# A change to a kernel

A Trainium2 kernel in raw Bass for eight cores. Each change is traced through the code before it is run; then its result is given, and at the end why.

## The inputs

From the reference program:

~~~python
D_MODEL = 1024
BATCH = 32
SEQ = 2048
DEPTH = 1
N_HEADS = 16
N_KV_HEADS = 4
HEAD_DIM = 64
D_ATTN = N_HEADS * HEAD_DIM
D_KV = N_KV_HEADS * HEAD_DIM
WINDOW = 128
BLOCK = 128
KSPAN = BLOCK + 2 * WINDOW
NEG_INF = -1e30
D_CONV = D_MODEL
CONV_WIDTH = 3
N_EXPERTS = 16
CAPACITY_FACTOR = 2
D_FF_EXPERT = 2048
DEEPNORM_ALPHA = (2.0 * DEPTH) ** 0.25
DEEPNORM_BETA = (8.0 * DEPTH) ** -0.25
LN_EPS = 1e-5
IN_SPLITS = (D_ATTN, D_KV, D_KV, D_CONV, D_CONV, D_CONV, D_MODEL, D_MODEL)
D_IN = sum(IN_SPLITS)
SPLIT_IDX = [int(c) for c in np.cumsum(IN_SPLITS)[:-1]]
def setup_inputs(seed: int = 0) -> dict:
    key = jax.random.key(seed)
    ks = jax.random.split(key, 18)
    f32 = jnp.float32
    nrm = lambda k, s: jax.random.normal(k, s, f32)
    L = DEPTH
    col_scale = np.ones((D_IN,), np.float32)
    col_scale[D_ATTN + D_KV:D_ATTN + 2 * D_KV] = DEEPNORM_BETA
    w_in = nrm(ks[3], (L, D_MODEL, D_IN)) * (D_MODEL ** -0.5) * jnp.asarray(col_scale)
    return {
        "x": nrm(ks[0], (BATCH, SEQ, D_MODEL)),
        "ln0_g": 1.0 + 0.02 * nrm(ks[1], (D_MODEL,)),
        "ln0_b": 0.02 * nrm(ks[2], (D_MODEL,)),
        "w_in": w_in,
        "conv_w": nrm(ks[4], (L, CONV_WIDTH, D_CONV)) * (CONV_WIDTH ** -0.5),
        "attn_sink": 0.5 * nrm(ks[5], (L, N_HEADS)),
        "w_attn_o": nrm(ks[6], (L, D_ATTN, D_MODEL)) * (D_ATTN ** -0.5) * DEEPNORM_BETA,
        "w_conv_o": nrm(ks[7], (L, D_CONV, D_MODEL)) * (D_CONV ** -0.5) * DEEPNORM_BETA,
        "w_out": nrm(ks[8], (L, D_MODEL, D_MODEL)) * (D_MODEL ** -0.5) * DEEPNORM_BETA,
        "ln1_g": 1.0 + 0.02 * nrm(ks[9], (L, D_MODEL)),
        "ln1_b": 0.02 * nrm(ks[10], (L, D_MODEL)),
        "w_router": nrm(ks[11], (L, D_MODEL, N_EXPERTS)) * (D_MODEL ** -0.5),
        "w_gate": nrm(ks[12], (L, N_EXPERTS, D_MODEL, D_FF_EXPERT)) * (D_MODEL ** -0.5),
        "w_up": nrm(ks[13], (L, N_EXPERTS, D_MODEL, D_FF_EXPERT)) * (D_MODEL ** -0.5),
        "w_down": nrm(ks[14], (L, N_EXPERTS, D_FF_EXPERT, D_MODEL)) * (D_FF_EXPERT ** -0.5) * DEEPNORM_BETA,
        "ln2_g": 1.0 + 0.02 * nrm(ks[15], (L, D_MODEL)),
        "ln2_b": 0.02 * nrm(ks[16], (L, D_MODEL)),
    }
~~~

## The kernel

This version passes the check below. Parts that the changes do not touch are left out, as marked.

~~~python
import numpy as np
import concourse.bass as bass
import concourse.mybir as mybir
from contextlib import ExitStack
from concourse.bass_utils import run_bass_kernel_spmd
F32 = mybir.dt.float32
BF16 = mybir.dt.bfloat16
I32 = mybir.dt.int32
U32 = mybir.dt.uint32
AF = mybir.ActivationFunctionType
ALU = mybir.AluOpType
D = 1024
SEQ = 2048
NT16 = SEQ // 128
NEXP = 16
CAP = 256
DFF = 2048
ALPHA = 2.0 ** 0.25
EPS = 1e-5
NCORES = 8
WBIG_COLS = 9728
OQ, OKV, OCONV, OE1, OE2, OWO = 0, 1024, 1536, 4608, 6656, 8704
NFS = 7
NZ = 4
HB = [(0, 7), (7, 14), (14, 16)]
def key_blocks(n):
    return [kb for kb in (n - 1, n, n + 1) if 0 <= kb < NT16]
class Program:
    def __init__(self, nseq):
        self.nseq = nseq
        self.steps = []
        self.seen = {}
        self.ordinal = {}
        self.pieces = []
        self.ring = 0
        self.ring_of = {}
        self.ring_user = {}
    def put(self, *st):
        k = st[0]
        self.seen[k] = self.seen.get(k, 0) + 1
        self.ordinal[st] = self.seen[k]
        self.steps.append(st)
        for _ in range({"q": 1, "k": 1, "v": 1, "ga": 2, "cv": 2, "gc": 2, "wo": 2}.get(k, 0)):
            self.ring_user[self.ring] = st
            self.ring_of.setdefault(st, []).append(self.ring)
            self.ring += 1
        if k == "qk":
            for kbi in range(len(key_blocks(st[2]))):
                self.ring_user[self.ring] = st + (kbi,)
                self.ring_of.setdefault(st, []).append(self.ring)
                self.ring += 1
    def at(self, *st):
        return self.ordinal[st]
def order_of_work(nseq):
    P = Program(nseq)
    npiece = nseq * 21
    state = {"issued": 0}
    def want(i):
        while state["issued"] < min(npiece + NEXP * 8 - 4, i + 3):
            P.put("wl", state["issued"])
            state["issued"] += 1
    def ln0_group(s, i):
        if i < NT16:
            P.put("ln0", s, i)
        if 1 <= i <= NT16:
            P.put("x16", s, i - 1)
            P.put("xtr", s, i - 1)
        if i + 2 < NT16 and i >= 1:
            P.put("xl", s, i + 2)
        if 2 <= i <= NT16 + 1:
            P.put("xev", s, i - 2)
    want(0)
    for t in range(3):
        P.put("xl", 0, t)
    for i in range(NT16 + 2):
        ln0_group(0, i)
    for s in range(nseq):
# ... lines 78 to 86 left out
        for t in range(NT16):
            P.put("v", s, t)
        want(p0 + 3)
        late = []
        for n in range(NT16):
            for g in range(4):
                P.put("qk", s, n, g)
                for st in late:
                    P.put(*st)
                late = [("pv", s, n, g)]
                if g == 3:
                    late.append(("on", s, n))
                    late.append(("otr", s, n))
        for st in late:
            P.put(*st)
        for c in range(8):
            want(p0 + 3 + c // 2)
            for tg in range(4):
# ... lines 105 to 120 left out
                P.put("xl", s + 1, t)
        for t in range(3):
            P.put("zl", s, t)
        for i in range(NT16 + 3):
            if i < NT16:
                P.put("wo", s, i)
            if 1 <= i <= NT16:
                P.put("x1b", s, i - 1)
                P.put("x1t", s, i - 1)
            if i + 3 < NT16:
                P.put("zl", s, i + 3)
            if 2 <= i <= NT16 + 1:
                P.put("rt", s, i - 2)
                P.put("sm", s, i - 2)
            if s + 1 < nseq:
                ln0_group(s + 1, i)
    P.put("topk")
    for j in range(2 * nseq):
        P.put("gath", 0, j)
    pi = npiece
    for e in range(NEXP - 1):
        if e + 1 < NEXP:
            for j in range(2 * nseq):
                P.put("gath", e + 1, j)
        P.put("wdl", e)
        for j in range(2 * nseq):
            P.put("xgt", e, j)
        for fg in range(4):
            want(pi)
            want(pi + 1)
            for fc in range(4):
                for so in range(0, 256 * nseq, 512):
                    P.put("gu", e, fg * 4 + fc, so)
            pi += 2
        if e == NEXP - 2:
            for i in range(4):
                P.put("wx", i)
        for j in range(2 * nseq):
            P.put("dn", e, j)
    last = NEXP - 1
    P.put("wdl", last)
    for j in range(2 * nseq):
        P.put("xgt", last, j)
    want(pi)
    want(pi + 1)
    late = []
    def one_fin():
        i = late.pop(0)
        if i % NT16 == 0:
            for m in range(NFS - 2):
                P.put("fl", i + m)
        if i % NT16 + NFS - 2 < NT16:
            P.put("fl", i + NFS - 2)
        P.put("fin", i)
        P.put("fo", i)
    for s in range(nseq):
        for f in range(16):
            P.put("gu", last, f, 256 * s)
            if f == 1 and s > 0:
                P.put("dn", last, 2 * s - 2)
                P.put("dn", last, 2 * s - 1)
            if late and f >= 8 or len(late) > 16 or (late and late[0] % 16 >= 8):
                one_fin()
        late += range(s * NT16, (s + 1) * NT16) if s + 1 < nseq else []
    P.put("dn", last, 2 * nseq - 2)
    P.put("dn", last, 2 * nseq - 1)
    late += range((nseq - 1) * NT16, nseq * NT16)
    while late:
        one_fin()
    return P
def build(nseq):
    NT = nseq * SEQ
    NJ = 2 * nseq
    NR = nseq * 16
    NG = NT // 8 // 128
    SOS = list(range(0, 256 * nseq, 512))
    nc = bass.Bass("TRN2", target_bir_lowering=False)
    P = order_of_work(nseq)
    at = P.at
    NPM = nseq * 21
    def din(name, shape, dt=F32):
        return nc.dram_tensor(name, shape, dt, kind="ExternalInput").ap()
# ... lines 203 to 215 left out
    out_d = nc.dram_tensor("out", [NT, D], F32, kind="ExternalOutput").ap()
    xn_d = nc.dram_tensor("xn_s", [NT, D], F32, kind="Internal").ap()
    x1b_d = nc.dram_tensor("x1b_s", [NT, D], BF16, kind="Internal").ap()
    acc_d = nc.dram_tensor("acc_s", [NT, D], F32, kind="Internal").ap()
    aff_d = nc.dram_tensor("aff_s", [64, SEQ], F32, kind="Internal").ap()
    ctx = ExitStack()
    with ctx:
        def sb(name, shape, dt):
            return ctx.enter_context(nc.sbuf_tensor("s_" + name, shape, dt))
        def sem(name):
            return ctx.enter_context(nc.semaphore(name))
# ... lines 227 to 233 left out
        sm_t = sb("sm", [16, 384], F32)
        gb01 = sb("gb01", [128, 4, D], F32)
        emat_t = sb("emat", [128, 6144], BF16)
        identb = sb("identb", [128, 128], BF16)
# ... lines 238 to 240 left out
        esink = sb("esink", [128, 16], F32)
# ... lines 242 to 244 left out
        mv_t = sb("mv", [128, 8, 2], F32)
        rs_t = sb("rstd", [128, 8, 2], F32)
        den_t = sb("den", [128, 2, 32], F32)
        cst_t = sb("consts", [128, 2], F32)
        ps_t = ctx.enter_context(nc.psum_tensor("p_ps", [128, 8, 512], F32))
# ... lines 250 to 255 left out
        xg = xnT_t[:, :].rearrange("p (a j d) -> p a j d", a=2, j=8)
        xgT = kv_t[:, 0:8192].rearrange("p (c t) -> p c t", c=8)
        hT = bufQ_t[:, :].rearrange("p (c t) -> p c t", c=16)
        wdv = bufY_t[:, :].rearrange("p (c n) -> p c n", c=16)
        gb2 = gb01[:, 0:2, :]
# ... lines 261 to 268 left out
        def Wf(off, n):
            return W_t[:, off:off + n]
        def Wb(off, n):
            return W_t[:, off:off + n].bitcast(BF16)
        def psb(b):
            return ps_t[:, b, :]
        def ps8b(b):
            return ps_t[:, b, :].bitcast(BF16).rearrange("p (c t) -> p c t", c=8)
        def xin(i):
            return Wf((i % 3) * 1024, 1024)
        def xn16(i):
            return bufY_t[:, (i % 2) * 1024:(i % 2 + 1) * 1024]
        def zb(i):
            return Wf(3072 + (i % NZ) * 1024, 1024)
        def x1b(i):
            return bufY_t[:, 2048 + (i % 2) * 1024:2048 + (i % 2 + 1) * 1024]
        def x1T(i):
            o = 4096 + (i % 2) * 2048
            return bufY_t[:, o:o + 2048].bitcast(F32).rearrange("p (c t) -> p c t", c=8)
        def fin(i):
            q = i % NFS
            if q == 0:
                return Wf(3072, 1024)
            if q < 3:
                return gb01[:, 1 + q, :]
            return bufQ_t[:, 8192 + (q - 3) * 2048:8192 + (q - 2) * 2048].bitcast(F32)
        def last_slot(i):
            if i < 2:
                v = xnT_t[:, i * 4096:(i + 1) * 4096]
            elif i == 2:
                v = emat_t[:, 0:4096]
            else:
                v = Wb(5120, 2048)
            return v.rearrange("p (k f) -> p k f", k=8)
        def hlast(s):
            return bufQ_t[:, (s % 2) * 4096:(s % 2 + 1) * 4096].rearrange("p (c t) -> p c t", c=16)
        def ye(i):
            return Wf(1024 + (i % 2) * 1024, 1024)
        ex = sm_t[0:16, 0:128]
        rsm = sm_t[0:16, 128:256]
        affo = sm_t[0:16, 256:384]
        names = {}
        for n in ("pe_xtr pe_q pe_k pe_v pe_qk pe_pv pe_otr pe_ga pe_cv pe_gc pe_wo pe_x1t pe_rt pe_sm pe_tk pe_xgt pe_gu pe_dn "
                  "a_const a_sq0 a_x16 a_xev a_q a_exp a_oev a_ga a_cc a_cy a_gc a_sq1 a_x1b a_x1t a_ex a_val a_xgt a_gu a_dn a_f a_self "
                  "v_mv0 v_ln0 v_k v_v v_em v_on v_ga v_u v_cy v_gc v_z v_mv1 v_ln1 v_sm v_aff v_idf v_idx v_xgt v_gu v_fmv v_fin v_self "
                  "g_const g_rs cst cstw afs tk gb2s wds").split():
            names[n] = sem(n)
        S = names
# ... lines 317 to 324 left out
        scs = [sem("sc%d" % i) for i in range(2)]
        fls = [sem("fl%d" % i) for i in range(NFS)]
        fss = [sem("fs%d" % i) for i in range(NFS)]
        blk0, blk_group = {}, []
        for st in P.steps:
            if st[0] == "qk":
                blk0[st[1:]] = len(blk_group)
                blk_group += [at(*st)] * len(key_blocks(st[2]))
        def freed(r):
            st = P.ring_user[r]
            k = st[0]
            if k == "qk":
                return S["a_exp"], blk0[st[1:4]] + st[4] + 1
            n = at(*st)
            if k in ("ga", "cv", "gc"):
                first = P.ring_of[st][0] == r
                return {"ga": (S["a_ga"], S["v_ga"]), "cv": (S["a_cc"], S["v_u"]), "gc": (S["a_gc"], S["v_gc"])}[k][0 if first else 1], n
            return {"q": S["a_q"], "k": S["v_k"], "v": S["v_v"], "wo": S["v_z"]}[k], n
# ... lines 343 to 358 left out
        def slot(p, n):
            return wsl_t[:, p % 4, 0:8 * n].rearrange("p (k f) -> p k f", k=8)
        def piece_in(p):
            return wls[p % 4], 16 * (p // 4 + 1)
        def group(e, out, pairs):
            n = len(pairs)
            ins = None
            for i, (l, r) in enumerate(pairs):
                ins = e.matmul(out, l, r, start=(i == 0), stop=(i == n - 1))
            return ins
        def pe(e):
            e.wait_ge(S["cst"], 16 * 7)
            e.wait_ge(S["cstw"], 16 * 2)
            for st in P.steps:
# ... lines 373 to 420 left out
                elif k == "pv":
# ... lines 422 to 427 left out
                        if s > 0:
                            e.wait_ge(S["a_x1t"], s * 16)
                            e.wait_ge(S["v_aff"], s * 16)
                    if g == 0 and n > 0:
                        e.wait_ge(S["v_on"], at("on", s, n - 1))
                    for r in range(4):
                        h = 4 * g + r
                        o = (h % 7) * 65
                        ins = group(e, ps_t[:, 4 + h // 7, o:o + 65],
                                    [(Wb(1536 + ((b0 + i) % 6) * 256, 256)[:, r * 128:(r + 1) * 128], vext[:, kb, g, :]) for i, kb in enumerate(kbs)])
                    ins.then_inc(S["pe_pv"], 1)
                elif k == "otr":
                    s, n = st[1:]
                    i = at(*st)
                    e.wait_ge(S["v_on"], i)
                    if n == 0:
                        e.wait_ge(S["a_xev"], (s + 1) * 16)
                    if i > 1:
# ... lines 446 to 464 left out
                elif k == "cv":
# ... lines 466 to 471 left out
                    for m, b in ((0, rr[0] % 4), (1, rr[1] % 4), (2, 4 + i % 3)):
                        if m < 2:
                            e.wait_ge(*freed(rr[m] - 4))
                        else:
                            e.wait_ge(S["v_on"], at("on", s, 15))
                            if i > 3:
                                e.wait_ge(S["v_cy"], i - 3)
                        group(e, psb(b), [(wv[:, q, m * 128:(m + 1) * 128], xnT[:, q, tsl]) for q in range(8)]).then_inc(S["pe_cv"], 1)
# ... lines 480 to 520 left out
                elif k == "xgt":
# ... lines 522 to 526 left out
                        e.wait_ge(S["a_oev"], nseq * 16)
                        e.wait_ge(S["a_val"], 1)
                        e.wait_ge(S["v_idx"], 1)
                    if i > 1:
                        e.wait_ge(S["a_xgt"], i // 2)
                        e.wait_ge(S["v_xgt"], (i - 1) // 2)
                    for c in range(8):
                        ins = e.transpose(ps8b(7)[:, c, :], xg[:, x % 2, j, c * 128:(c + 1) * 128], identb[:, :])
                    ins.then_inc(S["pe_xgt"], 1)
                elif k == "gu":
                    x, f, so = st[1:]
# ... lines 538 to 542 left out
                    e.wait_ge(S["a_xgt"], (x + 1) * NJ // 2)
                    e.wait_ge(S["v_xgt"], (x + 1) * NJ // 2)
                    for m, s_free in ((0, S["a_gu"]), (1, S["v_gu"])):
                        b = 2 * (i % 2) + m
                        if far:
                            w = (f // 4 - 2) * 2 + m
                            wv = last_slot(w)
# ... lines 550 to 552 left out
                            e.wait_ge(*piece_in(p + m))
                        if i > 2:
                            e.wait_ge(s_free, i - 2)
                        if x > 0 and f == 0 and so == 0:
                            e.wait_ge(S["a_dn"], x * NJ)
                        group(e, ps_t[:, b, 0:sn], [(wv[:, q, fc * 128:(fc + 1) * 128], xgT[:, q, so:so + sn]) for q in range(8)]
                              ).then_inc(S["pe_gu"], 1)
                elif k == "dn":
# ... lines 561 to 571 left out
                            e.wait_ge(S["v_xgt"], NEXP * NJ // 2)
                        e.wait_ge(S["v_aff"], nseq * 16)
                        e.wait_ge(S["a_x1t"], nseq * 16)
                    if i > 2:
                        e.wait_ge(S["a_dn"], i - 2)
                    if last:
                        hv = hlast(j // 2)[:, :, (j % 2) * 128:(j % 2) * 128 + 128]
# ... lines 579 to 582 left out
        def act(e):
# ... lines 584 to 586 left out
            for st in P.steps:
# ... lines 588 to 622 left out
                        if m >= 3:
                            e.wait_ge(S["v_em"], m - 2)
                        e.activation(out=Wf((m % 3) * 512, 512), in_=psb(P.ring_of[st][kbi] % 4), func=AF.Exp).then_inc(S["a_exp"], 1)
                elif k == "otr":
                    s, n = st[1:]
                    e.wait_ge(S["pe_otr"], at(*st))
                    if n == 0:
# ... lines 630 to 635 left out
                elif k == "ga" or k == "gc":
                    i = at(*st)
                    s, c, tg = st[1:]
                    e.wait_ge(S["pe_" + k], 2 * i - 1)
                    if c == 0 and tg == 0:
                        if k == "ga":
                            e.wait_ge(S["v_on"], at("on", s, 15))
                        else:
                            e.wait_ge(S["v_cy"], at("cvo", s, 7, 3))
                    if i > 2:
# ... lines 646 to 682 left out
                    if i >= 2:
                        e.wait_ge(S["pe_rt"], i - 1)
                    e.activation(out=x1T(i), in_=ps_t[:, 4:6, :].rearrange("p a (c t) -> p (a c) t", c=4), func=AF.Copy).then_inc(S["a_x1t"], 1)
                elif k == "rt":
                    s, t = st[1:]
                    i = s * 16 + t
                    e.wait_ge(S["pe_rt"], i + 1)
# ... lines 690 to 696 left out
                elif k == "xgt":
                    x, j = st[1:]
                    if j % 2 == 0:
                        e.wait_ge(S["pe_xgt"], at(*st))
                        if j == 0 and x > 0:
                            e.wait_ge(S["pe_gu"], 2 * x * 16 * len(SOS))
                        e.activation(out=xgT[:, :, j * 128:(j + 1) * 128], in_=ps8b(7), func=AF.Copy).then_inc(S["a_xgt"], 1)
                elif k == "gu":
                    x, f, so = st[1:]
                    i = at(*st)
                    sn = 512 if x < NEXP - 1 else 256
                    e.wait_ge(S["pe_gu"], 2 * i - 1)
                    if i > 2:
                        e.wait_ge(S["v_gu"], i - 2)
                    e.activation(out=Wf((i % 2) * 512, 512)[:, 0:sn], in_=ps_t[:, 2 * (i % 2), 0:sn], func=AF.Silu).then_inc(S["a_gu"], 1)
                elif k == "dn":
                    x, j = st[1:]
                    i = at(*st)
# ... lines 715 to 719 left out
                        e.wait_ge(scs[j % 2], 16 * ((i - 1) // 2))
                    e.activation(out=ye(j).rearrange("p (a f) -> p a f", a=2), in_=ps_t[:, b:b + 2, :], func=AF.Identity,
                                 scale=valT[:, half, col:col + 1]).then_inc(S["a_dn"], 1)
                elif k == "fin":
                    i = st[1]
                    f = fin(i)
                    q = i % 8
# ... lines 727 to 736 left out
        def dve(e):
            n_self = [0]
            def chain(ins):
                ins.then_inc(S["v_self"], 1)
                n_self[0] += 1
            def chained():
                e.wait_ge(S["v_self"], n_self[0])
# ... lines 744 to 747 left out
            for st in P.steps:
                k = st[0]
                if k == "ln0":
# ... lines 751 to 756 left out
                    chained()
                    e.bn_aggr(out=mv_t[:, q, :], in_=st_t[:, q, :]).then_inc(S["v_mv0"], 1)
                    e.wait_ge(S["v_mv0"], i + 1)
                    e.scalar_tensor_tensor(out=xt, in0=xt, scalar=mv_t[:, q, 0:1], in1=gb01[:, 0, :], op0=ALU.subtract, op1=ALU.mult)
                    e.wait_ge(S["a_sq0"], i + 1)
                    chain(e.reciprocal(out=rs_t[:, q, 0:1], in_=rs_t[:, q, 0:1]))
                    chained()
                    e.scalar_tensor_tensor(out=xt, in0=xt, scalar=rs_t[:, q, 0:1], in1=gb01[:, 1, :], op0=ALU.mult, op1=ALU.add
                                           ).then_inc(S["v_ln0"], 1)
# ... lines 766 to 770 left out
                    e.tensor_copy(kT[:, j, tg * 512:(tg + 1) * 512], psb(P.ring_of[st][0] % 4)).then_inc(S["v_k"], 1)
# ... lines 772 to 784 left out
                                        in0=Wf((m % 3) * 512, 512).rearrange("p (h t) -> p h t", h=4),
                                        in1=emat[:, kb - n + 1, 4 * g:4 * g + 4, :], op=ALU.mult).then_inc(S["v_em"], 1)
                elif k == "on":
                    s, n = st[1:]
                    i = at(*st)
                    den = den_t[:, n % 2, 0:16]
                    rden = den_t[:, n % 2, 16:32]
                    yat = Wb(3072 + (n % 2) * 512, 512)
                    e.wait_ge(S["pe_pv"], at("pv", s, n, 3))
                    if i > 2:
                        e.wait_ge(S["pe_otr"], i - 2)
                    if n < 2 and s > 0:
                        e.wait_ge(acs[0], 16 * s * 4)
                        e.wait_ge(S["pe_x1t"], s * 16)
                    for b, (h0, h1) in enumerate(HB):
                        ov = ps_t[:, 4 + b, 0:(h1 - h0) * 65].rearrange("p (h e) -> p h e", h=h1 - h0)
                        ins = e.tensor_tensor(out=den[:, h0:h1], in0=ov[:, :, 64], in1=esink[:, h0:h1], op=ALU.add)
                    chain(ins)
                    chained()
                    chain(e.reciprocal(out=rden, in_=den))
                    chained()
                    for b, (h0, h1) in enumerate(HB):
                        nh = h1 - h0
                        ov = ps_t[:, 4 + b, 0:nh * 65].rearrange("p (h e) -> p h e", h=nh)
                        ins = e.tensor_tensor(out=yat[:, h0 * 64:h1 * 64].rearrange("p (h e) -> p h e", h=nh), in0=ov[:, :, 0:64],
                                              in1=rden[:, h0:h1].unsqueeze(2).to_broadcast([128, nh, 64]), op=ALU.mult)
                    ins.then_inc(S["v_on"], 1)
                elif k == "ga":
                    s, c, tg = st[1:]
                    i = at(*st)
# ... lines 815 to 853 left out
                    e.tensor_tensor(out=qs, in0=t2, in1=qs, op=ALU.add).then_inc(S["v_gc"], 1)
                elif k == "wo":
# ... lines 856 to 867 left out
                    chained()
                    e.bn_aggr(out=mv_t[:, q, :], in_=st_t[:, q, :]).then_inc(S["v_mv1"], 1)
                    e.wait_ge(S["v_mv1"], i + 1)
                    e.scalar_tensor_tensor(out=z, in0=z, scalar=mv_t[:, q, 0:1], in1=gb01[:, 2, :], op0=ALU.subtract, op1=ALU.mult)
                    e.wait_ge(S["a_sq1"], i + 1)
                    chain(e.reciprocal(out=rs_t[:, q, 0:1], in_=rs_t[:, q, 0:1]))
                    chained()
                    e.scalar_tensor_tensor(out=z, in0=z, scalar=rs_t[:, q, 0:1], in1=gb01[:, 3, :], op0=ALU.mult, op1=ALU.add
                                           ).then_inc(S["v_ln1"], 1)
# ... lines 877 to 884 left out
                    e.tensor_tensor(out=affo, in0=ex, in1=rsm, op=ALU.mult).then_inc(S["v_aff"], 1)
# ... lines 886 to 901 left out
                    e.tensor_scalar(out=idxf, in0=idxf, scalar1=offs_t[0:NR, 0:1], scalar2=None, op0=ALU.add).then_inc(S["v_idf"], 1)
                    e.wait_ge(S["pe_tk"], 1)
                    e.tensor_copy(idxT[:, :, 0:NR], ps_t[:, 1, 0:128].rearrange("p (a c) -> p a c", a=2)[:, :, 0:NR]).then_inc(S["v_idx"], 1)
# ... lines 905 to 910 left out
                        e.tensor_copy(xgT[:, :, j * 128:(j + 1) * 128], ps8b(7)).then_inc(S["v_xgt"], 1)
                elif k == "gu":
# ... lines 913 to 919 left out
                    if f == 0 and so >= 512 and x == NEXP - 1:
                        e.wait_ge(S["pe_dn"], x * NJ + so // 128 - 2)
                    hv = hT[:, f, so:so + sn] if x < NEXP - 1 else hlast(so // 256)[:, f, :]
                    e.tensor_tensor(out=hv, in0=ps_t[:, 2 * (i % 2) + 1, 0:sn], in1=Wf((i % 2) * 512, 512)[:, 0:sn], op=ALU.mult
                                    ).then_inc(S["v_gu"], 1)
                elif k == "fin":
                    i = st[1]
                    q = i % 8
                    f = fin(i)
# ... lines 929 to 935 left out
                    chained()
                    e.scalar_tensor_tensor(out=mv_t[:, q, 1:2], in0=st_t[:, q, 1:2], scalar=1.0 / D, in1=st_t[:, q, 2:3], op0=ALU.mult,
                                           op1=ALU.subtract).then_inc(S["v_fmv"], 1)
                    chain(e.scalar_tensor_tensor(out=f, in0=f, scalar=mv_t[:, q, 0:1], in1=gb2[:, 0, :], op0=ALU.subtract, op1=ALU.mult))
                    chained()
                    e.wait_ge(S["g_rs"], i + 1)
                    e.scalar_tensor_tensor(out=f, in0=f, scalar=rs_t[:, q, 0:1], in1=gb2[:, 1, :], op0=ALU.mult, op1=ALU.add).then_inc(S["v_fin"], 1)
        def pool(e):
# ... lines 944 to 948 left out
            for st in P.steps:
# ... lines 950 to 1001 left out
                    c0 = 1024 + (i // 2) * 512
                    e.dma_start(out=last_slot(i), in_=(wg_d if i % 2 == 0 else wu_d)[x, :, c0:c0 + 512].rearrange("(k p) f -> p k f", p=128)
                                ).then_inc(wxs[i], 16)
                elif k == "fin":
                    i = st[1]
                    q = i % 8
                    if i == 0:
# ... lines 1009 to 1102 left out
def _alibi_table():
    slopes = (2.0 ** (-8.0 * np.arange(1, 17) / 16)).astype(np.float64)
    j = np.arange(128)[:, None]
    i = np.arange(128)[None, :]
    E = np.zeros((128, 3, 16, 128), np.float32)
    for typ, dist in enumerate((128 + i - j, np.abs(i - j), 128 + j - i)):
        valid = dist <= 128
        for h in range(16):
            E[:, typ, h, :] = np.where(valid, np.exp(-slopes[h] * dist), 0.0)
    return E.reshape(128, -1)
# ... lines 1113 to 1152 left out
_NC_CACHE = {}
def kernel(**inputs):
    x = np.asarray(inputs["x"], np.float32)
    B = x.shape[0]
    nseq = B // NCORES
    sh = _prep_shared(inputs)
    if nseq not in _NC_CACHE:
# ... lines 1160 to 1170 left out
~~~

## The check

Each version is built for the chip and then run in the instruction-level simulator with its race detector on. The run must end, and the outputs must be finite and agree with the reference within bounds. A version can fail by a data race, a semaphore race, a deadlock, NaN or inf, wrong values, a read of memory that it has not written, or a refusal by the build. The simulator fills memory that was never written with NaN and refuses most reads of bytes that still belong to an earlier tile. The race detector takes semaphore waits and drains, with what follows from them, as order. Queue order serves between TensorE's matmuls and transposes, except in the row-tile case below; on another engine it does not order a compute instruction's write after an earlier compute instruction's read, whatever the distance. It also counts as data races, when nothing orders them, two engines on one PSUM bank and 32-partition quadrant, reads included; two matmuls from different row tiles of one tiling mode into one bank and quadrant; and two Pool instructions in which different Q7 cores both read or both write the same 16 partitions, the cores being counted from each operand's start partition. A wait on an engine's compute instruction covers its earlier compute instructions. Most reads of SBUF or PSUM bytes last written under another tensor's name are refused, padding included.

## Change 1, to the kernel above

~~~diff
--- before.py
+++ after.py
@@ -22,7 +22,6 @@
 OQ, OKV, OCONV, OE1, OE2, OWO = 0, 1024, 1536, 4608, 6656, 8704
 NFS = 7
 NZ = 4
-HB = [(0, 7), (7, 14), (14, 16)]
 def key_blocks(n):
     return [kb for kb in (n - 1, n, n + 1) if 0 <= kb < NT16]
 class Program:
@@ -54,12 +53,17 @@
 def order_of_work(nseq):
     P = Program(nseq)
     npiece = nseq * 21
+    NJ = 2 * nseq
     state = {"issued": 0}
     def want(i):
         while state["issued"] < min(npiece + NEXP * 8 - 4, i + 3):
             P.put("wl", state["issued"])
             state["issued"] += 1
     def ln0_group(s, i):
+        if 2 <= i <= NT16 + 1:
+            P.put("xev", s, i - 2)
+        if 1 <= i <= NT16:
+            P.put("ln0b", s, i - 1)
         if i < NT16:
             P.put("ln0", s, i)
         if 1 <= i <= NT16:
@@ -67,8 +71,6 @@
             P.put("xtr", s, i - 1)
         if i + 2 < NT16 and i >= 1:
             P.put("xl", s, i + 2)
-        if 2 <= i <= NT16 + 1:
-            P.put("xev", s, i - 2)
     want(0)
     for t in range(3):
         P.put("xl", 0, t)
@@ -87,18 +89,17 @@
         for t in range(NT16):
             P.put("v", s, t)
         want(p0 + 3)
-        late = []
-        for n in range(NT16):
-            for g in range(4):
-                P.put("qk", s, n, g)
-                for st in late:
-                    P.put(*st)
-                late = [("pv", s, n, g)]
-                if g == 3:
-                    late.append(("on", s, n))
-                    late.append(("otr", s, n))
-        for st in late:
-            P.put(*st)
+        for b in range(4 * NT16 + 4):
+            if b < 4 * NT16:
+                P.put("qk", s, b // 4, b % 4)
+            if 1 <= b <= 4 * NT16:
+                P.put("pv", s, (b - 1) // 4, (b - 1) % 4)
+            if 2 <= b <= 4 * NT16 + 1:
+                P.put("on", s, (b - 2) // 4, (b - 2) % 4)
+            if 3 <= b <= 4 * NT16 + 2 and (b - 3) % 4 == 3:
+                P.put("otr", s, (b - 3) // 4)
+            if 4 <= b <= 4 * NT16 + 3 and (b - 4) % 4 == 3:
+                P.put("oev", s, (b - 4) // 4)
         for c in range(8):
             want(p0 + 3 + c // 2)
             for tg in range(4):
@@ -121,72 +122,82 @@
                 P.put("xl", s + 1, t)
         for t in range(3):
             P.put("zl", s, t)
-        for i in range(NT16 + 3):
+        for i in range(NT16 + 5):
+            if 4 <= i <= NT16 + 3:
+                P.put("ex", s, i - 4)
+            if 1 <= i <= NT16:
+                P.put("ln1b", s, i - 1)
             if i < NT16:
                 P.put("wo", s, i)
+            if 4 <= i <= NT16 + 3:
+                P.put("sm", s, i - 4)
+            if 2 <= i <= NT16 + 1:
+                P.put("x1t", s, i - 2)
+            if 3 <= i <= NT16 + 2:
+                P.put("rt", s, i - 3)
             if 1 <= i <= NT16:
                 P.put("x1b", s, i - 1)
-                P.put("x1t", s, i - 1)
             if i + 3 < NT16:
                 P.put("zl", s, i + 3)
-            if 2 <= i <= NT16 + 1:
-                P.put("rt", s, i - 2)
-                P.put("sm", s, i - 2)
             if s + 1 < nseq:
                 ln0_group(s + 1, i)
     P.put("topk")
-    for j in range(2 * nseq):
+    for j in range(NJ):
         P.put("gath", 0, j)
-    pi = npiece
+    want(npiece + 1)
+    P.put("wdl", 0)
+    for j in range(NJ):
+        P.put("xgt", 0, j)
     for e in range(NEXP - 1):
-        if e + 1 < NEXP:
-            for j in range(2 * nseq):
-                P.put("gath", e + 1, j)
-        P.put("wdl", e)
-        for j in range(2 * nseq):
-            P.put("xgt", e, j)
+        for j in range(NJ):
+            P.put("gath", e + 1, j)
         for fg in range(4):
-            want(pi)
-            want(pi + 1)
+            want(npiece + e * 8 + fg * 2)
+            want(npiece + e * 8 + fg * 2 + 1)
+            if e == NEXP - 2:
+                P.put("wx", fg)
             for fc in range(4):
                 for so in range(0, 256 * nseq, 512):
                     P.put("gu", e, fg * 4 + fc, so)
-            pi += 2
-        if e == NEXP - 2:
-            for i in range(4):
-                P.put("wx", i)
-        for j in range(2 * nseq):
+        want(npiece + e * 8 + 8)
+        want(npiece + e * 8 + 9)
+        for j in range(NJ):
+            for jj in range(0 if j == 0 else j + 1, min(j + 2, NJ)):
+                P.put("xgt", e + 1, jj)
             P.put("dn", e, j)
+        P.put("wdl", e + 1)
     last = NEXP - 1
-    P.put("wdl", last)
-    for j in range(2 * nseq):
-        P.put("xgt", last, j)
-    want(pi)
-    want(pi + 1)
-    late = []
+    ready = []
     def one_fin():
-        i = late.pop(0)
+        i = ready.pop(0)
         if i % NT16 == 0:
-            for m in range(NFS - 2):
+            for m in range(NFS - 3):
                 P.put("fl", i + m)
-        if i % NT16 + NFS - 2 < NT16:
-            P.put("fl", i + NFS - 2)
-        P.put("fin", i)
-        P.put("fo", i)
+        if i % NT16 + NFS - 3 < NT16:
+            P.put("fl", i + NFS - 3)
+        if i >= 2:
+            P.put("fo", i - 2)
+        P.put("fs", i)
+        if i >= 1:
+            P.put("fc", i - 1)
     for s in range(nseq):
         for f in range(16):
             P.put("gu", last, f, 256 * s)
             if f == 1 and s > 0:
                 P.put("dn", last, 2 * s - 2)
                 P.put("dn", last, 2 * s - 1)
-            if late and f >= 8 or len(late) > 16 or (late and late[0] % 16 >= 8):
+            if ready and (f >= 8 or ready[0] % NT16 >= 8):
                 one_fin()
-        late += range(s * NT16, (s + 1) * NT16) if s + 1 < nseq else []
-    P.put("dn", last, 2 * nseq - 2)
-    P.put("dn", last, 2 * nseq - 1)
-    late += range((nseq - 1) * NT16, nseq * NT16)
-    while late:
+        if s + 1 < nseq:
+            ready += range(s * NT16, (s + 1) * NT16)
+    P.put("dn", last, NJ - 2)
+    P.put("dn", last, NJ - 1)
+    ready += range((nseq - 1) * NT16, nseq * NT16)
+    while ready:
         one_fin()
+    P.put("fc", nseq * NT16 - 1)
+    P.put("fo", nseq * NT16 - 2)
+    P.put("fo", nseq * NT16 - 1)
     return P
 def build(nseq):
     NT = nseq * SEQ
@@ -310,7 +321,7 @@
         names = {}
         for n in ("pe_xtr pe_q pe_k pe_v pe_qk pe_pv pe_otr pe_ga pe_cv pe_gc pe_wo pe_x1t pe_rt pe_sm pe_tk pe_xgt pe_gu pe_dn "
                   "a_const a_sq0 a_x16 a_xev a_q a_exp a_oev a_ga a_cc a_cy a_gc a_sq1 a_x1b a_x1t a_ex a_val a_xgt a_gu a_dn a_f a_self "
-                  "v_mv0 v_ln0 v_k v_v v_em v_on v_ga v_u v_cy v_gc v_z v_mv1 v_ln1 v_sm v_aff v_idf v_idx v_xgt v_gu v_fmv v_fin v_self "
+                  "v_mv0 v_c0 v_c1 v_ln0 v_k v_v v_em v_on v_ga v_u v_cy v_gc v_z v_mv1 v_ln1 v_sm v_aff v_idf v_idx v_xgt v_gu v_fmv v_fce v_fin v_self "
                   "g_const g_rs cst cstw afs tk gb2s wds").split():
             names[n] = sem(n)
         S = names
@@ -325,6 +336,8 @@
         scs = [sem("sc%d" % i) for i in range(2)]
         fls = [sem("fl%d" % i) for i in range(NFS)]
         fss = [sem("fs%d" % i) for i in range(NFS)]
+        def pvb(st):
+            return 4 + at("pv", *st[1:]) % 3
         blk0, blk_group = {}, []
         for st in P.steps:
             if st[0] == "qk":
@@ -428,18 +441,16 @@
                         if s > 0:
                             e.wait_ge(S["a_x1t"], s * 16)
                             e.wait_ge(S["v_aff"], s * 16)
-                    if g == 0 and n > 0:
-                        e.wait_ge(S["v_on"], at("on", s, n - 1))
+                    if at(*st) > 3:
+                        e.wait_ge(S["v_on"], at(*st) - 3)
                     for r in range(4):
-                        h = 4 * g + r
-                        o = (h % 7) * 65
-                        ins = group(e, ps_t[:, 4 + h // 7, o:o + 65],
+                        ins = group(e, ps_t[:, pvb(st), r * 65:r * 65 + 65],
                                     [(Wb(1536 + ((b0 + i) % 6) * 256, 256)[:, r * 128:(r + 1) * 128], vext[:, kb, g, :]) for i, kb in enumerate(kbs)])
                     ins.then_inc(S["pe_pv"], 1)
                 elif k == "otr":
                     s, n = st[1:]
                     i = at(*st)
-                    e.wait_ge(S["v_on"], i)
+                    e.wait_ge(S["v_on"], 4 * i)
                     if n == 0:
                         e.wait_ge(S["a_xev"], (s + 1) * 16)
                     if i > 1:
@@ -473,7 +484,7 @@
                         if m < 2:
                             e.wait_ge(*freed(rr[m] - 4))
                         else:
-                            e.wait_ge(S["v_on"], at("on", s, 15))
+                            e.wait_ge(S["v_on"], at("on", s, 15, 3))
                             if i > 3:
                                 e.wait_ge(S["v_cy"], i - 3)
                         group(e, psb(b), [(wv[:, q, m * 128:(m + 1) * 128], xnT[:, q, tsl]) for q in range(8)]).then_inc(S["pe_cv"], 1)
@@ -527,11 +538,15 @@
                         e.wait_ge(S["a_oev"], nseq * 16)
                         e.wait_ge(S["a_val"], 1)
                         e.wait_ge(S["v_idx"], 1)
-                    if i > 1:
+                        e.wait_ge(S["v_aff"], nseq * 16)
+                    if x > 0 and j == 0:
+                        e.wait_ge(S["pe_gu"], 2 * x * 16 * len(SOS))
+                    if i > 2 and j % 2 == 0:
                         e.wait_ge(S["a_xgt"], i // 2)
-                        e.wait_ge(S["v_xgt"], (i - 1) // 2)
+                    if i > 2 and j % 2 == 1:
+                        e.wait_ge(S["v_xgt"], i // 2 - 1)
                     for c in range(8):
-                        ins = e.transpose(ps8b(7)[:, c, :], xg[:, x % 2, j, c * 128:(c + 1) * 128], identb[:, :])
+                        ins = e.transpose(ps8b(6 + j % 2)[:, c, :], xg[:, x % 2, j, c * 128:(c + 1) * 128], identb[:, :])
                     ins.then_inc(S["pe_xgt"], 1)
                 elif k == "gu":
                     x, f, so = st[1:]
@@ -543,7 +558,7 @@
                     e.wait_ge(S["a_xgt"], (x + 1) * NJ // 2)
                     e.wait_ge(S["v_xgt"], (x + 1) * NJ // 2)
                     for m, s_free in ((0, S["a_gu"]), (1, S["v_gu"])):
-                        b = 2 * (i % 2) + m
+                        b = 2 * ((i - 1) % 2) + m
                         if far:
                             w = (f // 4 - 2) * 2 + m
                             wv = last_slot(w)
@@ -553,7 +568,7 @@
                             e.wait_ge(*piece_in(p + m))
                         if i > 2:
                             e.wait_ge(s_free, i - 2)
-                        if x > 0 and f == 0 and so == 0:
+                        if x > 0 and f == 0 and b >= 2:
                             e.wait_ge(S["a_dn"], x * NJ)
                         group(e, ps_t[:, b, 0:sn], [(wv[:, q, fc * 128:(fc + 1) * 128], xgT[:, q, so:so + sn]) for q in range(8)]
                               ).then_inc(S["pe_gu"], 1)
@@ -572,7 +587,7 @@
                             e.wait_ge(S["v_xgt"], NEXP * NJ // 2)
                         e.wait_ge(S["v_aff"], nseq * 16)
                         e.wait_ge(S["a_x1t"], nseq * 16)
-                    if i > 2:
+                    if j >= 2:
                         e.wait_ge(S["a_dn"], i - 2)
                     if last:
                         hv = hlast(j // 2)[:, :, (j % 2) * 128:(j % 2) * 128 + 128]
@@ -623,7 +638,7 @@
                         if m >= 3:
                             e.wait_ge(S["v_em"], m - 2)
                         e.activation(out=Wf((m % 3) * 512, 512), in_=psb(P.ring_of[st][kbi] % 4), func=AF.Exp).then_inc(S["a_exp"], 1)
-                elif k == "otr":
+                elif k == "oev":
                     s, n = st[1:]
                     e.wait_ge(S["pe_otr"], at(*st))
                     if n == 0:
@@ -639,7 +654,7 @@
                     e.wait_ge(S["pe_" + k], 2 * i - 1)
                     if c == 0 and tg == 0:
                         if k == "ga":
-                            e.wait_ge(S["v_on"], at("on", s, 15))
+                            e.wait_ge(S["v_on"], at("on", s, 15, 3))
                         else:
                             e.wait_ge(S["v_cy"], at("cvo", s, 7, 3))
                     if i > 2:
@@ -683,7 +698,7 @@
                     if i >= 2:
                         e.wait_ge(S["pe_rt"], i - 1)
                     e.activation(out=x1T(i), in_=ps_t[:, 4:6, :].rearrange("p a (c t) -> p (a c) t", c=4), func=AF.Copy).then_inc(S["a_x1t"], 1)
-                elif k == "rt":
+                elif k == "ex":
                     s, t = st[1:]
                     i = s * 16 + t
                     e.wait_ge(S["pe_rt"], i + 1)
@@ -700,7 +715,7 @@
                         e.wait_ge(S["pe_xgt"], at(*st))
                         if j == 0 and x > 0:
                             e.wait_ge(S["pe_gu"], 2 * x * 16 * len(SOS))
-                        e.activation(out=xgT[:, :, j * 128:(j + 1) * 128], in_=ps8b(7), func=AF.Copy).then_inc(S["a_xgt"], 1)
+                        e.activation(out=xgT[:, :, j * 128:(j + 1) * 128], in_=ps8b(6), func=AF.Copy).then_inc(S["a_xgt"], 1)
                 elif k == "gu":
                     x, f, so = st[1:]
                     i = at(*st)
@@ -708,7 +723,7 @@
                     e.wait_ge(S["pe_gu"], 2 * i - 1)
                     if i > 2:
                         e.wait_ge(S["v_gu"], i - 2)
-                    e.activation(out=Wf((i % 2) * 512, 512)[:, 0:sn], in_=ps_t[:, 2 * (i % 2), 0:sn], func=AF.Silu).then_inc(S["a_gu"], 1)
+                    e.activation(out=Wf((i % 2) * 512, 512)[:, 0:sn], in_=ps_t[:, 2 * ((i - 1) % 2), 0:sn], func=AF.Silu).then_inc(S["a_gu"], 1)
                 elif k == "dn":
                     x, j = st[1:]
                     i = at(*st)
@@ -720,7 +735,7 @@
                         e.wait_ge(scs[j % 2], 16 * ((i - 1) // 2))
                     e.activation(out=ye(j).rearrange("p (a f) -> p a f", a=2), in_=ps_t[:, b:b + 2, :], func=AF.Identity,
                                  scale=valT[:, half, col:col + 1]).then_inc(S["a_dn"], 1)
-                elif k == "fin":
+                elif k == "fs":
                     i = st[1]
                     f = fin(i)
                     q = i % 8
@@ -757,8 +772,14 @@
                     chained()
                     e.bn_aggr(out=mv_t[:, q, :], in_=st_t[:, q, :]).then_inc(S["v_mv0"], 1)
                     e.wait_ge(S["v_mv0"], i + 1)
-                    e.scalar_tensor_tensor(out=xt, in0=xt, scalar=mv_t[:, q, 0:1], in1=gb01[:, 0, :], op0=ALU.subtract, op1=ALU.mult)
+                    e.scalar_tensor_tensor(out=xt, in0=xt, scalar=mv_t[:, q, 0:1], in1=gb01[:, 0, :], op0=ALU.subtract, op1=ALU.mult
+                                           ).then_inc(S["v_c0"], 1)
+                elif k == "ln0b":
+                    i = at(*st) - 1
+                    q = i % 4
+                    xt = xin(i)
                     e.wait_ge(S["a_sq0"], i + 1)
+                    e.wait_ge(S["v_c0"], i + 1)
                     chain(e.reciprocal(out=rs_t[:, q, 0:1], in_=rs_t[:, q, 0:1]))
                     chained()
                     e.scalar_tensor_tensor(out=xt, in0=xt, scalar=rs_t[:, q, 0:1], in1=gb01[:, 1, :], op0=ALU.mult, op1=ALU.add
@@ -785,30 +806,24 @@
                                         in0=Wf((m % 3) * 512, 512).rearrange("p (h t) -> p h t", h=4),
                                         in1=emat[:, kb - n + 1, 4 * g:4 * g + 4, :], op=ALU.mult).then_inc(S["v_em"], 1)
                 elif k == "on":
-                    s, n = st[1:]
-                    i = at(*st)
-                    den = den_t[:, n % 2, 0:16]
-                    rden = den_t[:, n % 2, 16:32]
-                    yat = Wb(3072 + (n % 2) * 512, 512)
-                    e.wait_ge(S["pe_pv"], at("pv", s, n, 3))
-                    if i > 2:
-                        e.wait_ge(S["pe_otr"], i - 2)
+                    s, n, g = st[1:]
+                    i = at(*st)
+                    den = den_t[:, i % 2, 0:4]
+                    rden = den_t[:, i % 2, 16:20]
+                    yat = Wb(3072 + (n % 2) * 512, 512)[:, g * 256:(g + 1) * 256]
+                    ov = ps_t[:, pvb(st), 0:260].rearrange("p (h e) -> p h e", h=4)
+                    e.wait_ge(S["pe_pv"], at("pv", s, n, g))
+                    if i > 8:
+                        e.wait_ge(S["pe_otr"], (i - 1) // 4 - 1)
                     if n < 2 and s > 0:
                         e.wait_ge(acs[0], 16 * s * 4)
                         e.wait_ge(S["pe_x1t"], s * 16)
-                    for b, (h0, h1) in enumerate(HB):
-                        ov = ps_t[:, 4 + b, 0:(h1 - h0) * 65].rearrange("p (h e) -> p h e", h=h1 - h0)
-                        ins = e.tensor_tensor(out=den[:, h0:h1], in0=ov[:, :, 64], in1=esink[:, h0:h1], op=ALU.add)
-                    chain(ins)
+                    chain(e.tensor_tensor(out=den, in0=ov[:, :, 64], in1=esink[:, 4 * g:4 * g + 4], op=ALU.add))
                     chained()
                     chain(e.reciprocal(out=rden, in_=den))
                     chained()
-                    for b, (h0, h1) in enumerate(HB):
-                        nh = h1 - h0
-                        ov = ps_t[:, 4 + b, 0:nh * 65].rearrange("p (h e) -> p h e", h=nh)
-                        ins = e.tensor_tensor(out=yat[:, h0 * 64:h1 * 64].rearrange("p (h e) -> p h e", h=nh), in0=ov[:, :, 0:64],
-                                              in1=rden[:, h0:h1].unsqueeze(2).to_broadcast([128, nh, 64]), op=ALU.mult)
-                    ins.then_inc(S["v_on"], 1)
+                    e.tensor_tensor(out=yat.rearrange("p (h e) -> p h e", h=4), in0=ov[:, :, 0:64],
+                                    in1=rden.unsqueeze(2).to_broadcast([128, 4, 64]), op=ALU.mult).then_inc(S["v_on"], 1)
                 elif k == "ga":
                     s, c, tg = st[1:]
                     i = at(*st)
@@ -868,8 +883,15 @@
                     chained()
                     e.bn_aggr(out=mv_t[:, q, :], in_=st_t[:, q, :]).then_inc(S["v_mv1"], 1)
                     e.wait_ge(S["v_mv1"], i + 1)
-                    e.scalar_tensor_tensor(out=z, in0=z, scalar=mv_t[:, q, 0:1], in1=gb01[:, 2, :], op0=ALU.subtract, op1=ALU.mult)
+                    e.scalar_tensor_tensor(out=z, in0=z, scalar=mv_t[:, q, 0:1], in1=gb01[:, 2, :], op0=ALU.subtract, op1=ALU.mult
+                                           ).then_inc(S["v_c1"], 1)
+                elif k == "ln1b":
+                    s, t = st[1:]
+                    i = s * 16 + t
+                    q = 4 + i % 4
+                    z = zb(i)
                     e.wait_ge(S["a_sq1"], i + 1)
+                    e.wait_ge(S["v_c1"], i + 1)
                     chain(e.reciprocal(out=rs_t[:, q, 0:1], in_=rs_t[:, q, 0:1]))
                     chained()
                     e.scalar_tensor_tensor(out=z, in0=z, scalar=rs_t[:, q, 0:1], in1=gb01[:, 3, :], op0=ALU.mult, op1=ALU.add
@@ -920,9 +942,9 @@
                     if f == 0 and so >= 512 and x == NEXP - 1:
                         e.wait_ge(S["pe_dn"], x * NJ + so // 128 - 2)
                     hv = hT[:, f, so:so + sn] if x < NEXP - 1 else hlast(so // 256)[:, f, :]
-                    e.tensor_tensor(out=hv, in0=ps_t[:, 2 * (i % 2) + 1, 0:sn], in1=Wf((i % 2) * 512, 512)[:, 0:sn], op=ALU.mult
+                    e.tensor_tensor(out=hv, in0=ps_t[:, 2 * ((i - 1) % 2) + 1, 0:sn], in1=Wf((i % 2) * 512, 512)[:, 0:sn], op=ALU.mult
                                     ).then_inc(S["v_gu"], 1)
-                elif k == "fin":
+                elif k == "fs":
                     i = st[1]
                     q = i % 8
                     f = fin(i)
@@ -936,8 +958,13 @@
                     chained()
                     e.scalar_tensor_tensor(out=mv_t[:, q, 1:2], in0=st_t[:, q, 1:2], scalar=1.0 / D, in1=st_t[:, q, 2:3], op0=ALU.mult,
                                            op1=ALU.subtract).then_inc(S["v_fmv"], 1)
-                    chain(e.scalar_tensor_tensor(out=f, in0=f, scalar=mv_t[:, q, 0:1], in1=gb2[:, 0, :], op0=ALU.subtract, op1=ALU.mult))
-                    chained()
+                    e.scalar_tensor_tensor(out=f, in0=f, scalar=mv_t[:, q, 0:1], in1=gb2[:, 0, :], op0=ALU.subtract, op1=ALU.mult
+                                           ).then_inc(S["v_fce"], 1)
+                elif k == "fc":
+                    i = st[1]
+                    q = i % 8
+                    f = fin(i)
+                    e.wait_ge(S["v_fce"], i + 1)
                     e.wait_ge(S["g_rs"], i + 1)
                     e.scalar_tensor_tensor(out=f, in0=f, scalar=rs_t[:, q, 0:1], in1=gb2[:, 1, :], op0=ALU.mult, op1=ALU.add).then_inc(S["v_fin"], 1)
         def pool(e):
@@ -1002,7 +1029,7 @@
                     c0 = 1024 + (i // 2) * 512
                     e.dma_start(out=last_slot(i), in_=(wg_d if i % 2 == 0 else wu_d)[x, :, c0:c0 + 512].rearrange("(k p) f -> p k f", p=128)
                                 ).then_inc(wxs[i], 16)
-                elif k == "fin":
+                elif k == "fs":
                     i = st[1]
                     q = i % 8
                     if i == 0:
~~~

### Trace

1. Hunks in order.
- `HB` is removed. The order program moves `xev` and adds `ln0b`; it splits `on` per head group and adds `oev`; it moves `ex`, `sm`, `rt`, `x1t` and adds `ln1b`; it interleaves `xgt` of expert e+1 with `dn` of e; it moves `wdl` and `wx`; it splits `fin` into `fs` and `fc`, with `fo` delayed.
- Semaphores `v_c0`, `v_c1`, `v_fce` are added, and `pvb` selects banks 4 to 6.
- PE: `pv` and `otr` waits and banks, `cv` wait, `xgt` banks 6 and 7 with new waits, `gu` banks `2*((i-1)%2)+m`, the `a_dn` wait moved to `f == 0 and b >= 2`, and the `dn` wait changed to `j >= 2`.
- ACT and DVE: matching banks, `oev`, `ex`, the split norms, small `den` slices. Pool: `fs` renamed.

2. Attention banks. `pvb` gives 4 + ordinal % 3. `pv` number 4 reuses the bank of number 1, and `e.wait_ge(S["v_on"], at(*st) - 3)` asks for 1. Number 64 asks for 61. The four heads take 260 fp32, within a bank's 512. `on` number i has the same ordinal as its `pv`, so `pvb(st)` names the same bank. The bank handover closes.

3. `yat` has two slots by n. `on` 9 (n=2, g=0) waits `pe_otr` ≥ (8)//4 - 1 = 1, the transpose of n=0. Number 64 waits 14, the transpose of n=13, which shares slot 1 with n=15. `otr` waits `v_on` ≥ 4*i, all four groups. Closed.

4. `den` and `rden` have two slots by i. Could `on` i+2 overwrite `rden` while the multiply of `on` i still reads it? The DVE queue alone does not order that. `on` i+1 performs `chained()` on increments of instructions after that multiply, and a wait covers earlier instructions, so `on` i+2 writes after it. Closed.

5. Does the attention pipeline lock? At b, PE issues `qk` b, then `pv` b-1, which needs `on` b-4; DVE reaches that step earlier in its own list. `otr` at b needs `on` b-3, also issued earlier. No cycle is visible.

6. Norm splits. `ln0b` i waits `a_sq0` and `v_c0` at i+1; its centred write is therefore complete before the in-place scale. The index is `at(*st) - 1`, the same as the tile. `x16` i-1 follows `ln0b` i-1 in the list. `ln1b` does the same with `v_c1`. ACT's `x1t` i waits `pe_rt` ≥ i-1; on PE `rt` i-2 is at loop index i+1, before `x1t` i at i+2. `sm` i-4 follows `ex` i-4. No cycle.

7. `xgt` banks. With BATCH 32 and 8 cores, nseq is 4 and NJ is 8. i=3 (j=2) waits `a_xgt` ≥ 1; i=4 (j=3) waits `v_xgt` ≥ 1; i=9 (j=0, expert 1) waits `a_xgt` ≥ 4. Each bank 6 or 7 is evacuated before reuse. The overwrite of `xgT` follows the `pe_gu` wait. Closed.

8. Finals. `fl` i+4 uses the slot of i-3, whose `fo` was put one call earlier. At i=16, `fl` 19 uses the slot of 12, whose `fo` was put at 14. `fc` waits `v_fce` and `g_rs` at i+1. Closed. The Pool's waits for `wx` are left out, so its earlier place cannot be settled.

9. Which banks does an ordinary `dn` use? Its bank line is left out. ACT reads `ps_t[:, b:b + 2, :]`, a pair, and the wait on `a_dn` i-2 means two pairs in turn. In the passing code the next expert's `xgt` writes bank 7 with no wait on `a_dn`, so ordinary pairs avoid 7. Two disjoint pairs need four banks, and 4, 5, 6 are only three, so at least one pair touches a `gu` bank, 0 to 3. The new `b >= 2` guard says those are 2 and 3, which leaves 4 and 5 for the other pair beside `xgt` in 6.

10. Does the moved guard protect banks 2 and 3 for experts 1 to 14? `SOS` is [0, 512], 32 `gu` per expert. The first has odd i, so banks 0 and 1. The second is f=0, so=512, even i, banks 2 and 3: the guard fires with `a_dn` ≥ x*8. Closed for those experts.

11. Does it fire for expert 15? There the loop is `for s ... for f`: `P.put("gu", last, f, 256 * s)`. The first step, f=0, has i = 15*32+1 = 481, odd, banks 0 and 1: `b >= 2` is false. The second is f=1, i=482, banks 2 and 3: `f == 0` is false. So neither waits for `a_dn` ≥ 120. The former condition, `f == 0 and so == 0`, did fire at the first step.

12. Does anything else order f=1 after the last `dn` evacuations of expert 14? Its `s_free` waits are `a_gu` and `v_gu` ≥ 480, the last `gu` of expert 14, which ACT issues before those `dn` steps. The `a_xgt` wait is 64; the interleave puts `xgt` 6 before `dn` 5, so that evacuation precedes `dn` 5, 6, 7 on ACT. `v_xgt` is DVE's. The pieces for f=0 to 3 are requested before the `dn` loop of expert 14. PE's own `dn` j=7 (ordinal 120) waits only `a_dn` ≥ 118, that is j=5. So the evacuations of j=6 and j=7 are unordered against f=1, and one of them reads the pair that f=1 writes.

13. Could a later wait hide it? f=3 (i=484) waits `a_gu` ≥ 482, which ACT reaches after `dn` 7, but f=1 has already been issued. If the `dn` pair were 0 and 1, f=0 would be the unguarded writer instead. The Trainium skill's PSUM page says a TensorE write beside a ScalarE read on one bank and quadrant is a collision, and PE issue order says nothing of ACT.

14. Forecast: the pieces before expert 15 hold on the printed lines. The first fault is the `gu` of expert 15, f=1, whose writes to banks 2 and 3 have no order with ACT's read of expert 14's last `dn` outputs. No printed wait closes this on any schedule. A race is expected; wrong values would come only after it. The remaining doubt is the left-out `gu` and `dn` lines.

Verdict before the run: it fails with a data race (chance of passing: 6 in 100).

### Result

The version failed with a data race.

~~~text
PsumBankConflict: PSUM bank conflict (core 0): Activation READ(p_ps) and the earlier PE WRITE(p_ps) both use PSUM bank 2, partitions 0-31, and nothing orders them: the earlier instruction is PE instruction #28345 and engine Activation is only synchronized with PE instructions through #28324.
Prior Instruction I-36066 :  PE Matmult out=[dt.float32@p_ps_set+1024:[[4096, 128], [1, 256]]] in=[dt.bfloat16@s_kv_set+4096:[[8256, 128], [1, 256]], dt.bfloat16@s_wsl_set+2176:[[16384, 128], [1, 128]]] start_tensor_calc=False stop_tensor_calc=False tile_size=(128, 128) tile_position=(0, 0) 
Current Instruction I-44969 : ACT Activation out=[dt.float32@s_W_set+2048:[[7680, 128], [1, 1024]]] in=[dt.float32@p_ps_set+1024:[[4096, 128], [1, 1024]], 0, dt.float32@s_W_set+4990:[[7680, 128], [1, 1]], 0] func=ActivationFunctionType.Identity  update:S[a_dn]++1
~~~

## Trying a fix

Steps 11 and 12 found this: PE instruction #28345 is the 256-column `gu` of expert 15, f=1, writing bank 2. The ACT read into s_W+2048 is an odd-j `dn`, hence j=7 of expert 14. The `a_dn` guard must follow the expert's second `gu` ordinal, whatever its f.

~~~diff
--- before.py
+++ after.py
@@ -569,5 +569,5 @@
                         if i > 2:
                             e.wait_ge(s_free, i - 2)
-                        if x > 0 and f == 0 and b >= 2:
+                        if x > 0 and i == x * 16 * len(SOS) + 2:
                             e.wait_ge(S["a_dn"], x * NJ)
                         group(e, ps_t[:, b, 0:sn], [(wv[:, q, fc * 128:(fc + 1) * 128], xgT[:, q, so:so + sn]) for q in range(8)]
~~~

The guard now fires at i=482, the first writer of banks 2 and 3 in expert 15, and stays at the same step for experts 1 to 14. It asks for `a_dn` of 120, which ACT reaches before its first `gu` of expert 15, so no cycle arises. It also covers the last expert's first two `dn` steps, which lost their own wait. The left-out bank lines and the split finals after this point remain the risk. Chance of passing: 82 in 100.

The patched version passed the check.

The run confirms that ordering expert 15's second `gu` after `a_dn` ≥ 120 removes the reported conflict; the split finals and the rest of the change also passed with it. The patched version was not run on a chip. It cures the fault and adds no more order than needed, giving up only the overlap of that `gu` step's matmuls with expert 14's last `dn` evacuation. No other printed place shows the slip.

## Why change 1 failed

The deciding rule, from the check and the Trainium skill's PSUM page, is that two engines may not use one bank and quadrant unordered. Before the change, `f == 0 and so == 0` held at the first `gu` step of every expert after expert 0, so the wait came before any `gu` bank was rewritten for that expert. A chip could be harmed (not run): that page reports collision errors and wrong reads, and the matmul may overwrite unread results.

The trace in hindsight. The forecast was right, by the right cause; steps 11 and 12 decided it, and they hold. Step 1 slips in one word: the step `ex` is not moved but added, and takes over what ACT did under `rt`. Step 9 inferred the `dn` pair from left-out lines; the message settles that an odd j reads banks 2 and 3, while the pair for even j stays unprinted. That narrows step 12's "one of them" to j=7. Step 8 left `wx` open on unseen Pool lines; the patched version passes without touching it, which settles it for the simulator only.

To carry over. When a bank-reuse wait is tied to loop indices and a bank parity, evaluate its condition for every loop order that reaches it, including the last expert's, and confirm it fires at or before the first write to the guarded banks, or that another wait gives the same order.
